# A change to a kernel

A Trainium2 kernel in Tile for eight cores. Each change is traced through the code before it is run; then its result is given, and at the end why.

## The inputs

From the reference program:

~~~python
D_MODEL = 1024
BATCH = 1
SEQ = 256
DEPTH = 1
MEM_LEN = 256
POOL_WIDTH = D_MODEL // 2
POOL_WINDOWS = (2, 4, 8, 16)
POOL_GROUP = POOL_WIDTH // len(POOL_WINDOWS)
ATTN_WIDTH = D_MODEL - POOL_WIDTH
ATTN_HEAD_DIM = 64
ATTN_HEADS = ATTN_WIDTH // ATTN_HEAD_DIM
IN_WIDTH = POOL_WIDTH + 3 * ATTN_WIDTH
MOBA_BLOCK = 256
MOBA_TOPK = 3
Q_CHUNK = 16
XATTN_HEADS = 4
XATTN_HEAD_DIM = D_MODEL // XATTN_HEADS
D_FF = -(-8 * D_MODEL // (3 * 256)) * 256
DEEPNORM_ALPHA = (2.0 * DEPTH) ** 0.25
DEEPNORM_BETA = (8.0 * DEPTH) ** -0.25
LN_EPS = 1e-5
kernel_name = "hymba_pool_moba_deepnorm_layer"
_drawn_inputs = setup_float32
def setup_float32(seed: int = 0) -> dict:
    key = jax.random.key(0)
    ks = jax.random.split(key, 20)
    f32 = jnp.float32
    nrm = lambda k, shape, s: jax.random.normal(k, shape, f32) * s
    L, D = DEPTH, D_MODEL
    return {
        "x": nrm(ks[0], (BATCH, SEQ, D), 1.0),
        "mem": nrm(ks[1], (BATCH, MEM_LEN, D), 1.0),
        "w_in": nrm(ks[2], (L, D, IN_WIDTH), D ** -0.5),
        "w_pool": nrm(ks[3], (L, len(POOL_WINDOWS), POOL_GROUP, POOL_GROUP), POOL_GROUP ** -0.5),
        "pool_scale": 1.0 + nrm(ks[4], (L, POOL_WIDTH), 0.02),
        "w_out": nrm(ks[5], (L, D, D), D ** -0.5 * DEEPNORM_BETA),
        "ln1_g": 1.0 + nrm(ks[6], (L, D), 0.02),
        "ln1_b": nrm(ks[7], (L, D), 0.02),
        "w_xq": nrm(ks[8], (L, D, D), D ** -0.5),
        "w_xkv": nrm(ks[9], (L, D, 2 * D), D ** -0.5),
        "w_xo": nrm(ks[10], (L, D, D), D ** -0.5 * DEEPNORM_BETA),
        "ln2_g": 1.0 + nrm(ks[11], (L, D), 0.02),
        "ln2_b": nrm(ks[12], (L, D), 0.02),
        "w_gate": nrm(ks[13], (L, D, D_FF), D ** -0.5),
        "w_up": nrm(ks[14], (L, D, D_FF), D ** -0.5),
        "w_down": nrm(ks[15], (L, D_FF, D), D_FF ** -0.5 * DEEPNORM_BETA),
        "ln3_g": 1.0 + nrm(ks[16], (L, D), 0.02),
        "ln3_b": nrm(ks[17], (L, D), 0.02),
    }
def setup_float32(seed=0):
    import zlib
    import numpy as np
    out = dict(_drawn_inputs(seed))
    spreads = {}
    factors = {'pool_scale': 8.0,
     'ln1_b': 2.761,
     'ln2_g': 2.728,
     'ln2_b': 2.769,
     'ln3_g': 2.861,
     'ln3_b': 2.874}
    for name, (base, spread) in spreads.items():
        noise = np.random.default_rng([zlib.crc32(name.encode()), seed]).standard_normal(out[name].shape)
        drawn = base * np.exp(spread * noise) if base else spread * noise
        out[name] = __import__('jax').numpy.asarray(drawn.astype(out[name].dtype))
    for name, factor in factors.items():
        out[name] = (out[name] * factor).astype(out[name].dtype)
    return out
def setup_inputs():
    return {k: jnp.asarray(v).astype(jnp.bfloat16) for k, v in setup_float32(0).items()}
~~~

## The kernel

This version passes the check below.

~~~python
import numpy as np
import ml_dtypes
import concourse.bass as bass
from concourse import mybir
BF = mybir.dt.bfloat16
F32 = mybir.dt.float32
ALU = mybir.AluOpType
ACTF = mybir.ActivationFunctionType
AX = mybir.AxisListType
G8 = [list(range(8))]
ALPHA = 2.0 ** 0.25
NEG = -1.0e30
EPS = 1e-5
def input_shard_spec():
    c8 = ("core_a", "core_b", "hbm")
    h4 = ("core_a", "core_b")
    return {
        "w_pool": (None, h4, None, "hbm"),
        "pool_scale": (None, c8),
        "w_xq": (None, None, h4),
        "w_gate": (None, None, c8),
        "w_up": (None, None, c8),
        "w_down": (None, c8, None),
    }
def _core_tables():
    out = np.zeros((8, 128, 640), np.float32)
    t = np.arange(256)
    a_hi = np.float32(np.asarray(ALPHA, np.float32).astype(ml_dtypes.bfloat16))
    a_lo = np.float32(ALPHA) - a_hi
    for c in range(8):
        w = (2, 4, 8, 16)[c // 2]
        d = t[None, :] - t[:, None]
        m = ((d >= 0) & (d < w)) / np.minimum(t + 1, w)[None, :].astype(np.float32)
        m = m - np.eye(256)
        out[c, :, :512] = m.reshape(2, 128, 256).transpose(1, 0, 2).reshape(128, 512)
        sel = np.zeros((256, 32), np.float32)
        for half in range(2):
            for i in range(16):
                sel[c * 32 + 2 * i + half, half * 16 + i] = 1.0
        s2 = sel.reshape(2, 128, 32).transpose(1, 0, 2)
        both = np.stack([s2 * a_hi, s2 * a_lo], axis=2)
        out[c, :, 512:] = both.reshape(128, 128)
    return out.astype(ml_dtypes.bfloat16)
def _const_table():
    eye = np.eye(128, dtype=np.float32)
    a_hi = np.float32(np.asarray(ALPHA, np.float32).astype(ml_dtypes.bfloat16))
    a_lo = np.float32(ALPHA) - a_hi
    p = np.arange(128)
    mask = np.where(p[None, :] <= p[:, None], 0.0, NEG).astype(np.float32)
    z = np.zeros((128, 128), np.float32)
    return np.concatenate([eye, mask, z, mask, eye * a_hi, eye * a_lo], axis=1).astype(ml_dtypes.bfloat16)
def _block_mean():
    p = np.arange(128)
    return ((p[:, None] % 32) == (p[None, :] % 32)).astype(np.float32) * 0.25
def kernel(tc, ins, outs):
    nc = tc.nc
    out = outs[0]
    pid = nc.sync.partition_id()
    x = ins["x"][0]
    mem = ins["mem"][0]
    w_in = ins["w_in"][0]
    w_out = ins["w_out"][0]
    w_xkv = ins["w_xkv"][0]
    t_core = nc.inline_tensor(_core_tables(), name="core_tables")
    t_const = nc.inline_tensor(_const_table(), name="const_table")
    t_blk = nc.inline_tensor(_block_mean(), name="block_mean")
    with tc.sbuf_pool(name="sb", bufs=1) as sb, tc.psum_pool(name="ps", bufs=8) as pp:
        def S(shape, name, dt=BF):
            return sb.tile(shape, dt, name=name)
        def P(shape, dt=F32):
            return pp.tile(shape, dt, name="bank", tag="bank")
        cst = S([128, 768], "cst")
        ident = cst[:, 0:128]
        mask3 = cst[:, 128:512]
        a_hi, a_lo = cst[:, 512:640], cst[:, 640:768]
        blk = S([128, 128], "blk", F32)
        tab = S([128, 640], "tab")
        x_sb = S([128, 2, 1024], "x_sb")
        mem_sb = S([128, 2, 1024], "mem_sb")
        wqk = S([128, 8, 128], "wqk")
        wuv = S([128, 8, 192], "wuv")
        wpool = S([128, 64], "wpool")
        pscale_b = S([64, 1], "pscale_b")
        pscale = S([64, 1], "pscale", F32)
        wout = S([128, 8, 1024], "wout")
        wxk = S([128, 8, 256], "wxk")
        wxv = S([128, 8, 256], "wxv")
        wxq = S([128, 8, 256], "wxq")
        wxo = S([128, 8, 1024], "wxo")
        wg = S([128, 8, 352], "wg")
        wu = S([128, 8, 352], "wu")
        wd = S([128, 3, 1024], "wd")
        gb = [S([128, 256], f"gb{i}") for i in range(6)]
        e1s, e1r = S([128, 8, 32], "e1s"), S([128, 8, 32], "e1r")
        e2s, e2r = S([128, 8, 128], "e2s"), S([128, 8, 128], "e2r")
        e3s, e3r = S([128, 2, 8, 16], "e3s"), S([128, 2, 8, 16], "e3r")
        e4s, e4r = S([128, 256], "e4s"), S([128, 8, 256], "e4r")
        e5s = [S([128, 8, 128], f"e5s{i}") for i in range(2)]
        e5r = [S([128, 8, 128], f"e5r{i}") for i in range(2)]
        e6s, e6r = S([128, 256], "e6s"), S([128, 2048], "e6r")
        zeps, expo = S([128, 2], "zeps", F32), S([128, 1], "expo", F32)
        nc.gpsimd.memset(zeps[:, 0:1], 0.0)
        nc.gpsimd.memset(zeps[:, 1:2], EPS)
        nc.gpsimd.memset(expo[:], -0.5)
        dma = nc.sync.dma_start
        def after(inst, dep):
            tc.add_manual_dep(
                inst.ins, dep.ins.name,
                mybir.DependencyInfo(mybir.DependencyClass.Sync, mybir.DependencyReason.DATA),
                reason="load window",
            )
        dma(out=x_sb[:, 0], in_=x[0:128, :])
        nc.scalar.dma_start(out=cst[:], in_=t_const[:, :])
        dma(out=x_sb[:, 1], in_=x[128:256, :])
        kp = "(k p) n -> p k n"
        with nc.allow_non_contiguous_dma(reason="head columns"):
            dma(out=wqk[:, :, 0:64], in_=w_in[:, bass.ds(pid * 64 + 512, 64)].rearrange(kp, p=128))
            dma(out=wqk[:, :, 64:128], in_=w_in[:, bass.ds(pid * 64 + 1024, 64)].rearrange(kp, p=128))
            dma(out=wuv[:, :, 128:192], in_=w_in[:, bass.ds(pid * 64 + 1536, 64)].rearrange(kp, p=128))
            dma(out=wuv[:, :, 0:128], in_=w_in[:, bass.ds((pid // 2) * 128, 128)].rearrange(kp, p=128))
        dma(out=tab[:], in_=t_core[bass.ds(pid, 1), :, :].rearrange("o p f -> p (o f)"))
        dma(out=wpool[:], in_=ins["w_pool"][0, 0])
        dma(out=pscale_b[:], in_=ins["pool_scale"][0].rearrange("(p o) -> p o", o=1))
        dma(out=wout[0:64], in_=w_out[0:512, :].rearrange("(c p) n -> p c n", p=64))
        dma(out=wout[64:128], in_=w_out[512:1024, :].rearrange("(c p) n -> p c n", p=64))
        dma(out=blk[:], in_=t_blk[:, :])
        for mt in range(2):
            dma(out=mem_sb[:, mt], in_=mem[mt * 128:(mt + 1) * 128, :])
        def gb_load(i, nm):
            src = ins[nm][0].rearrange("(j o c) -> j o c", j=4, o=1).to_broadcast([4, 32, 256])
            return dma(out=gb[i][:], in_=src)
        gb_load(0, "ln1_g")
        gb_load(1, "ln1_b")
        with tc.collective(
            replica_groups=G8,
            shared_outs=[e1r[:], e2r[:], e3r[:], e4r[:], e5r[0][:], e5r[1][:], e6r[:]],
            sems=7,
        ) as cc:
            sems = cc.sems
            A2A = dict(rearrange="R p S f -> S p R f")
            def transposed(src, name):
                dst = S([128, 8, 256], name)
                for tt in range(2):
                    ps = P([128, 8, 128], BF)
                    for k in range(8):
                        nc.tensor.transpose(ps[:, k, :], src[:, tt, k * 128:(k + 1) * 128], ident)
                    for q, eng in ((0, nc.vector.tensor_copy), (1, nc.scalar.copy)):
                        eng(out=dst[:, 4 * q:4 * q + 4, tt * 128:(tt + 1) * 128], in_=ps[:, 4 * q:4 * q + 4, :])
                return dst
            xT = transposed(x_sb, "xT")
            qk_ps = P([128, 256])
            for k in range(8):
                nc.tensor.matmul(qk_ps[:], wqk[:, k, :], xT[:, k, :], start=(k == 0), stop=(k == 7))
            qT, kT = S([64, 256], "qT"), S([64, 256], "kT")
            nc.scalar.mul(qT[:], qk_ps[0:64, :], 0.125)
            nc.vector.tensor_copy(kT[:], qk_ps[64:128, :])
            s_ps = P([128, 384])
            nc.tensor.matmul(s_ps[:], ident, mask3, start=True, stop=True)
            nc.tensor.matmul(s_ps[:, 0:128], qT[:, 0:128], kT[:, 0:128], start=False, stop=True, skip_group_check=True)
            nc.tensor.matmul(s_ps[:, 128:384], qT[:, 128:256], kT[:], start=False, stop=True, skip_group_check=True)
            nm, sm, rs = S([128, 2], "nm", F32), S([128, 2], "sm", F32), S([128, 2], "rs", F32)
            pe, pn = S([128, 384], "pe"), S([128, 384], "pn")
            spans = ((0, 0, 128), (1, 128, 384))
            for i, a, b in spans:
                nc.vector.reduce_max(nm[:, i:i + 1], s_ps[:, a:b], axis=AX.X, negate=True)
                nc.scalar.activation(pe[:, a:b], s_ps[:, a:b], ACTF.Exp, bias=nm[:, i:i + 1], accum_out=sm[:, i:i + 1])
                nc.vector.reciprocal(rs[:, i:i + 1], sm[:, i:i + 1])
                nc.vector.tensor_scalar_mul(pn[:, a:b], pe[:, a:b], rs[:, i:i + 1])
            u_sb, v_sb = S([128, 2, 128], "u_sb"), S([128, 2, 64], "v_sb")
            for tt in range(2):
                uv = P([128, 192])
                for k in range(8):
                    nc.tensor.matmul(uv[:], xT[:, k, tt * 128:(tt + 1) * 128], wuv[:, k, :], start=(k == 0), stop=(k == 7))
                nc.scalar.copy(v_sb[:, tt, :], uv[:, 128:192])
                nc.vector.tensor_copy(u_sb[:, tt, :], uv[:, 0:128])
            pt_ps = P([128, 384], BF)
            for i in range(3):
                nc.tensor.transpose(pt_ps[:, i * 128:(i + 1) * 128], pn[:, i * 128:(i + 1) * 128], ident)
            pt = S([128, 384], "pt")
            nc.vector.tensor_copy(pt[:], pt_ps[:])
            o_ps = P([128, 256])
            nc.tensor.matmul(o_ps[64:128, :], v_sb[:, 0, :], pt[:, 0:256], start=True, stop=True)
            nc.tensor.matmul(o_ps[64:128, 128:256], v_sb[:, 1, :], pt[:, 256:384], start=False, stop=True, skip_group_check=True)
            nc.vector.tensor_copy(pscale[:], pscale_b[:])
            po_ps = P([128, 256])
            nc.tensor.matmul(po_ps[:], u_sb[:, 0, :], tab[:, 0:256], start=True, stop=True)
            nc.tensor.matmul(po_ps[:, 128:256], u_sb[:, 1, :], tab[:, 384:512], start=False, stop=True, skip_group_check=True)
            po = S([128, 256], "po")
            nc.scalar.copy(po[:], po_ps[:])
            mx_ps = P([64, 256])
            nc.tensor.matmul(mx_ps[:], wpool[:], po[:], start=True, stop=True)
            perm = "p (s i h) -> p s h i"
            kw = dict(s=8, h=2)
            e1v = e1s[:].rearrange("p s (h i) -> p s h i", h=2)
            nc.scalar.activation(e1v[0:64], mx_ps[:].rearrange(perm, **kw), ACTF.Copy, scale=pscale[:])
            e1_src = nc.vector.tensor_copy(e1v[64:128], o_ps[64:128, :].rearrange(perm, **kw))
            n = cc.remote_dma_broadcast_einops(e1r[:], e1s[:], remote_sem=sems[0], **A2A)
            cc.wait_inc(sems[0], n, acquire=[e1r[:]])
            hd = pid // 2
            for w, src in (
                (wxk, w_xkv[:, bass.ds(hd * 256, 256)]),
                (wxq, ins["w_xq"][0]),
                (wxv, w_xkv[:, bass.ds(hd * 256 + 1024, 256)]),
            ):
                after(dma(out=w[:], in_=src.rearrange(kp, p=128)), e1_src)
            def rows_ps():
                return P([128, 256])
            r1 = rows_ps()
            for tt in range(2):
                for hl in range(2):
                    lhs = tab[:, 512 + tt * 64 + hl * 32:512 + tt * 64 + hl * 32 + 32]
                    for j in range(4):
                        nc.tensor.matmul(r1[32 * j:32 * j + 32, :], lhs, x_sb[:, tt, j * 256:(j + 1) * 256],
                                         start=(tt == 0 and hl == 0), stop=True, skip_group_check=True)
            for k in range(8):
                for j in range(4):
                    nc.tensor.matmul(r1[32 * j:32 * j + 32, :], e1r[:, k, :], wout[:, k, j * 256:(j + 1) * 256],
                                     start=False, stop=True, skip_group_check=True)
            def layer_norm(ps, i, hout):
                st6 = S([128, 6], f"st6_{i}", F32)
                st = S([128, 2], f"st_{i}", F32)
                var, rstd = S([128, 1], f"var_{i}", F32), S([128, 1], f"rstd_{i}", F32)
                mv = S([128, 2], f"mv_{i}", F32)
                n1 = S([128, 256], f"n1_{i}", F32)
                nc.vector.bn_stats(st6[:], ps[:])
                nc.vector.bn_aggr(st[:], st6[:])
                nc.vector.scalar_tensor_tensor(st[:, 1:2], st[:, 0:1], st[:, 0:1], st[:, 1:2], ALU.mult, ALU.add)
                mps = P([128, 2])
                nc.tensor.matmul(mps[:], blk[:], st[:], start=True, stop=True)
                nc.vector.tensor_tensor(mv[:], mps[:], zeps[:], ALU.add)
                nc.vector.scalar_tensor_tensor(var[:], mv[:, 0:1], mv[:, 0:1], mv[:, 1:2], ALU.mult, ALU.subtract, reverse1=True)
                nc.gpsimd.tensor_tensor(rstd[:], var[:], expo[:], ALU.pow)
                nc.vector.scalar_tensor_tensor(n1[:], ps[:], mv[:, 0:1], gb[2 * i][:], ALU.subtract, ALU.mult)
                return nc.vector.scalar_tensor_tensor(hout[:], n1[:], rstd[:], gb[2 * i + 1][:], ALU.mult, ALU.add)
            h1 = S([128, 256], "h1")
            layer_norm(r1, 0, h1)
            def transpose_rows(h):
                ps = P([128, 2, 128], BF)
                for hf in range(2):
                    nc.tensor.transpose(ps[:, hf, :], h[:, hf * 128:(hf + 1) * 128], ident)
                return ps
            h1t = transpose_rows(h1)
            h1t_h = h1t[:].rearrange("p f (j h i) -> p h (f j) i", j=4, h=2)
            e2v = e2s[:].rearrange("p (d h) (k i) -> p h d k i", h=2, k=8)
            for half, eng in ((0, nc.vector.tensor_copy), (1, nc.scalar.copy)):
                for d in range(4):
                    e2_src = eng(out=e2v[:, half, d], in_=h1t_h[:, half])
            n = cc.remote_dma_broadcast_einops(e2r[:], e2s[:], remote_sem=sems[1], **A2A)
            cc.wait_inc(sems[1], n, acquire=[e2r[:]])
            for q in range(4):
                after(dma(out=wxo[:, 2 * q:2 * q + 2, :], in_=ins["w_xo"][0][q * 256:(q + 1) * 256, :].rearrange(kp, p=128)), e2_src)
            for i, nm_ in ((2, "ln2_g"), (3, "ln2_b")):
                after(gb_load(i, nm_), e2_src)
            memT = transposed(mem_sb, "memT")
            xkT, xv = S([128, 2, 256], "xkT"), S([128, 2, 256], "xv")
            for dc in range(2):
                ps = P([128, 256])
                for k in range(8):
                    nc.tensor.matmul(ps[:], wxk[:, k, dc * 128:(dc + 1) * 128], memT[:, k, :], start=(k == 0), stop=(k == 7))
                nc.scalar.copy(xkT[:, dc, :], ps[:])
            for mt in range(2):
                ps = P([128, 256])
                for k in range(8):
                    nc.tensor.matmul(ps[:], memT[:, k, mt * 128:(mt + 1) * 128], wxv[:, k, :], start=(k == 0), stop=(k == 7))
                nc.scalar.copy(xv[:, mt, :], ps[:])
            xqT = S([128, 2, 128], "xqT")
            q_ps = [P([128, 128]) for _ in range(2)]
            for dc in range(2):
                for f in range(2):
                    for j in range(4):
                        kk = f * 4 + j
                        nc.tensor.matmul(q_ps[dc][:], wxq[:, 2 * j + f, dc * 128:(dc + 1) * 128],
                                         e2r[:, :, kk * 16:(kk + 1) * 16], start=(kk == 0), stop=(kk == 7))
                if dc == 0:
                    nc.scalar.mul(xqT[:, dc, :], q_ps[dc][:], 1.0 / 16)
                else:
                    nc.vector.tensor_scalar_mul(xqT[:, dc, :], q_ps[dc][:], 1.0 / 16)
            xs_ps = P([128, 256])
            for dc in range(2):
                nc.tensor.matmul(xs_ps[:], xqT[:, dc, :], xkT[:, dc, :], start=(dc == 0), stop=(dc == 1))
            xnm, xsm, xrs = S([128, 1], "xnm", F32), S([128, 1], "xsm", F32), S([128, 1], "xrs", F32)
            xpe, xpn = S([128, 256], "xpe"), S([128, 256], "xpn")
            nc.vector.reduce_max(xnm[:], xs_ps[:], axis=AX.X, negate=True)
            nc.scalar.activation(xpe[:], xs_ps[:], ACTF.Exp, bias=xnm[:], accum_out=xsm[:])
            nc.vector.reciprocal(xrs[:], xsm[:])
            nc.vector.tensor_scalar_mul(xpn[:], xpe[:], xrs[:])
            xpt_ps = P([128, 2, 128], BF)
            for mc in range(2):
                nc.tensor.transpose(xpt_ps[:, mc, :], xpn[:, mc * 128:(mc + 1) * 128], ident)
            xpt = S([128, 2, 128], "xpt")
            nc.vector.tensor_copy(xpt[:], xpt_ps[:])
            xo_ps = P([128, 2, 128])
            for dc in range(2):
                for mc in range(2):
                    nc.tensor.matmul(xo_ps[:, dc, :], xv[:, mc, dc * 128:(dc + 1) * 128], xpt[:, mc, :],
                                     start=(mc == 0), stop=(mc == 1))
            e3_src = nc.vector.tensor_copy(
                e3s[:].rearrange("p d r i -> p (d r i)"), xo_ps[:].rearrange("p d t -> p (d t)"))
            n = cc.remote_dma_broadcast_einops(e3r[:], e3s[:], remote_sem=sems[2], rearrange="R p d S i -> S p d R i")
            cc.wait_inc(sems[2], n, acquire=[e3r[:]])
            for w, nm_ in ((wg, "w_gate"), (wu, "w_up")):
                after(dma(out=w[:], in_=ins[nm_][0].rearrange(kp, p=128)), e3_src)
            wdn = ins["w_down"][0]
            after(dma(out=wd[:, 0:2, :], in_=wdn[0:256, :].rearrange(kp, p=128)), e3_src)
            after(dma(out=wd[0:96, 2, :], in_=wdn[256:352, :]), e3_src)
            for i, nm_ in ((4, "ln3_g"), (5, "ln3_b")):
                after(gb_load(i, nm_), e3_src)
            r2 = rows_ps()
            nc.tensor.matmul(r2[:], a_hi, h1[:], start=True, stop=True, skip_group_check=True)
            nc.tensor.matmul(r2[:], a_lo, h1[:], start=False, stop=True, skip_group_check=True)
            e3v = e3r[:].rearrange("p c r i -> p c (r i)")
            for hh in range(4):
                for dc in range(2):
                    for j in range(4):
                        nc.tensor.matmul(r2[32 * j:32 * j + 32, :], e3v[:, dc, hh * 32:(hh + 1) * 32], wxo[:, hh * 2 + dc, j * 256:(j + 1) * 256],
                                         start=False, stop=True, skip_group_check=True)
            h2 = S([128, 256], "h2")
            layer_norm(r2, 1, h2)
            h2t = transpose_rows(h2)
            nc.vector.tensor_copy(e4s[:], h2t[:].rearrange("p f t -> p (f t)"))
            n = cc.remote_dma_broadcast_einops(e4r[:], e4s[:], remote_sem=sems[3], repeat="R p f -> S p R f")
            cc.wait_inc(sems[3], n, acquire=[e4r[:]])
            act = S([128, 3, 256], "act")
            for ft in range(3):
                fw = 128 if ft < 2 else 96
                pair = []
                for w in (wg, wu):
                    ps = P([128, 256])
                    for f in range(2):
                        for j in range(4):
                            kk = f * 4 + j
                            nc.tensor.matmul(ps[0:fw, :], w[:, 2 * j + f, ft * 128:ft * 128 + fw],
                                             e4r[:, :, kk * 32:(kk + 1) * 32], start=(kk == 0), stop=(kk == 7))
                    pair.append(ps)
                sg = S([128, 256], f"sg{ft}", F32)
                nc.scalar.activation(sg[0:fw, :], pair[0][0:fw, :], ACTF.Silu)
                nc.vector.tensor_tensor(act[0:fw, ft, :], sg[0:fw, :], pair[1][0:fw, :], ALU.mult)
            for half in range(2):
                for c4 in range(4):
                    ch = half * 4 + c4
                    ps = P([128, 256])
                    for ft in range(3):
                        fw = 128 if ft < 2 else 96
                        nc.tensor.matmul(ps[:], wd[0:fw, ft, ch * 128:(ch + 1) * 128], act[0:fw, ft, :],
                                         start=(ft == 0), stop=(ft == 2))
                    dst = e5s[half][:, :, c4 * 32:(c4 + 1) * 32]
                    src = ps[:].rearrange("p (r t) -> p r t", r=8)
                    if c4 % 2:
                        nc.scalar.copy(dst, src)
                    else:
                        nc.vector.tensor_copy(dst, src)
                n = cc.remote_dma_broadcast_einops(e5r[half][:], e5s[half][:], remote_sem=sems[4 + half], **A2A)
                cc.wait_inc(sems[4 + half], n, acquire=[e5r[half][:]])
            r3 = rows_ps()
            nc.tensor.matmul(r3[:], a_hi, h2[:], start=True, stop=True, skip_group_check=True)
            nc.tensor.matmul(r3[:], a_lo, h2[:], start=False, stop=True, skip_group_check=True)
            for half in range(2):
                for r in range(8):
                    for c2 in range(2):
                        for jj in range(2):
                            j = half * 2 + jj
                            c4 = jj * 2 + c2
                            nc.tensor.matmul(r3[32 * j:32 * j + 32, c2 * 128:(c2 + 1) * 128],
                                             e5r[half][:, r, c4 * 32:(c4 + 1) * 32], ident,
                                             start=False, stop=True, skip_group_check=True)
            layer_norm(r3, 2, e6s)
            n = cc.remote_dma_broadcast_einops(
                e6r[:], e6s[:], remote_sem=sems[6], repeat="R (j h a) c -> S (R a) (j h c)", sizes=dict(j=4, h=2))
            cc.wait_inc(sems[6], n, acquire=[e6r[:]])
        ov = out[0].rearrange("(p h) (j c) -> p h j c", h=2, j=4)
        fv = e6r[:].rearrange("p (j h c) -> p h j c", j=4, h=2)
        for half, eng in ((0, nc.sync), (1, nc.scalar)):
            eng.dma_start(out=ov[:, half], in_=fv[:, half])
~~~

## The check

Each version is built for the chip and then run in the instruction-level simulator with its race detector on. The run must end, and the outputs must be finite and agree with the reference within bounds. A version can fail by a data race, a semaphore race, a deadlock, NaN or inf, wrong values, a read of memory that it has not written, or a refusal by the build. The simulator fills memory that was never written with NaN and refuses most reads of bytes that still belong to an earlier tile. Tile gives a tile its slot at its first write; tiles of one tag take their slots in the order in which the code first writes them, while other ready work may be reordered; a deadlock over slots is found when the kernel is built.

## Change 1, to the kernel above

~~~diff
--- before.py
+++ after.py
@@ -4,11 +4,14 @@
 from concourse import mybir
 BF = mybir.dt.bfloat16
 F32 = mybir.dt.float32
+F32R = mybir.dt.float32r
 ALU = mybir.AluOpType
 ACTF = mybir.ActivationFunctionType
 AX = mybir.AxisListType
 G8 = [list(range(8))]
 ALPHA = 2.0 ** 0.25
+A_HI = float(np.asarray(ALPHA, np.float32).astype(ml_dtypes.bfloat16))
+A_LO = ALPHA - A_HI
 NEG = -1.0e30
 EPS = 1e-5
 def input_shard_spec():
@@ -25,8 +28,6 @@
 def _core_tables():
     out = np.zeros((8, 128, 640), np.float32)
     t = np.arange(256)
-    a_hi = np.float32(np.asarray(ALPHA, np.float32).astype(ml_dtypes.bfloat16))
-    a_lo = np.float32(ALPHA) - a_hi
     for c in range(8):
         w = (2, 4, 8, 16)[c // 2]
         d = t[None, :] - t[:, None]
@@ -38,20 +39,9 @@
             for i in range(16):
                 sel[c * 32 + 2 * i + half, half * 16 + i] = 1.0
         s2 = sel.reshape(2, 128, 32).transpose(1, 0, 2)
-        both = np.stack([s2 * a_hi, s2 * a_lo], axis=2)
+        both = np.stack([s2 * A_HI, s2 * A_LO], axis=2)
         out[c, :, 512:] = both.reshape(128, 128)
     return out.astype(ml_dtypes.bfloat16)
-def _const_table():
-    eye = np.eye(128, dtype=np.float32)
-    a_hi = np.float32(np.asarray(ALPHA, np.float32).astype(ml_dtypes.bfloat16))
-    a_lo = np.float32(ALPHA) - a_hi
-    p = np.arange(128)
-    mask = np.where(p[None, :] <= p[:, None], 0.0, NEG).astype(np.float32)
-    z = np.zeros((128, 128), np.float32)
-    return np.concatenate([eye, mask, z, mask, eye * a_hi, eye * a_lo], axis=1).astype(ml_dtypes.bfloat16)
-def _block_mean():
-    p = np.arange(128)
-    return ((p[:, None] % 32) == (p[None, :] % 32)).astype(np.float32) * 0.25
 def kernel(tc, ins, outs):
     nc = tc.nc
     out = outs[0]
@@ -62,18 +52,37 @@
     w_out = ins["w_out"][0]
     w_xkv = ins["w_xkv"][0]
     t_core = nc.inline_tensor(_core_tables(), name="core_tables")
-    t_const = nc.inline_tensor(_const_table(), name="const_table")
-    t_blk = nc.inline_tensor(_block_mean(), name="block_mean")
     with tc.sbuf_pool(name="sb", bufs=1) as sb, tc.psum_pool(name="ps", bufs=8) as pp:
         def S(shape, name, dt=BF):
             return sb.tile(shape, dt, name=name)
         def P(shape, dt=F32):
             return pp.tile(shape, dt, name="bank", tag="bank")
-        cst = S([128, 768], "cst")
-        ident = cst[:, 0:128]
-        mask3 = cst[:, 128:512]
-        a_hi, a_lo = cst[:, 512:640], cst[:, 640:768]
-        blk = S([128, 128], "blk", F32)
+        ident_t, mask, perm_t = S([128, 128], "ident"), S([128, 128], "mask"), S([128, 128], "perm")
+        ahi_t, alo_t = S([128, 128], "ahi"), S([128, 128], "alo")
+        blk, b32 = S([128, 128], "blk", F32R), S([128, 32], "b32", F32)
+        ones1, eps2 = S([1, 128], "ones1", F32), S([1, 4], "eps2", F32)
+        signs = S([128, 2], "signs", F32)
+        expo = S([128, 1], "expo", F32)
+        ident, a_hi, a_lo = ident_t[:], ahi_t[:], alo_t[:]
+        g = nc.gpsimd
+        g.memset(ident, 1.0)
+        g.affine_select(ident, ident, pattern=[[-1, 128]], base=0, channel_multiplier=1, compare_op=ALU.is_equal, fill=0.0)
+        g.memset(mask[:], 0.0)
+        g.affine_select(mask[:], mask[:], pattern=[[-1, 128]], base=0, channel_multiplier=1, compare_op=ALU.is_ge, fill=NEG)
+        g.tensor_copy(perm_t[:].rearrange("p (h j i) -> p h j i", h=2, j=4), ident.rearrange("p (j h i) -> p h j i", j=4, h=2))
+        g.tensor_scalar_mul(a_hi, ident, A_HI)
+        g.tensor_scalar_mul(a_lo, ident, A_LO)
+        g.tensor_tensor(b32[:], ident[:, 0:32], ident[:, 32:64], ALU.add)
+        g.tensor_tensor(b32[:], b32[:], ident[:, 64:96], ALU.add)
+        g.tensor_tensor(b32[:], b32[:], ident[:, 96:128], ALU.add)
+        for j in range(4):
+            nc.vector.tensor_scalar_mul(blk[:, 32 * j:32 * j + 32], b32[:], 0.25)
+        g.memset(ones1[:], 1.0)
+        g.memset(eps2[:], 0.0)
+        g.memset(eps2[:, 2:3], EPS)
+        g.memset(signs[:, 0:1], 1.0)
+        g.memset(signs[:, 1:2], -1.0)
+        g.memset(expo[:], -0.5)
         tab = S([128, 640], "tab")
         x_sb = S([128, 2, 1024], "x_sb")
         mem_sb = S([128, 2, 1024], "mem_sb")
@@ -98,10 +107,6 @@
         e5s = [S([128, 8, 128], f"e5s{i}") for i in range(2)]
         e5r = [S([128, 8, 128], f"e5r{i}") for i in range(2)]
         e6s, e6r = S([128, 256], "e6s"), S([128, 2048], "e6r")
-        zeps, expo = S([128, 2], "zeps", F32), S([128, 1], "expo", F32)
-        nc.gpsimd.memset(zeps[:, 0:1], 0.0)
-        nc.gpsimd.memset(zeps[:, 1:2], EPS)
-        nc.gpsimd.memset(expo[:], -0.5)
         dma = nc.sync.dma_start
         def after(inst, dep):
             tc.add_manual_dep(
@@ -109,9 +114,9 @@
                 mybir.DependencyInfo(mybir.DependencyClass.Sync, mybir.DependencyReason.DATA),
                 reason="load window",
             )
-        dma(out=x_sb[:, 0], in_=x[0:128, :])
-        nc.scalar.dma_start(out=cst[:], in_=t_const[:, :])
-        dma(out=x_sb[:, 1], in_=x[128:256, :])
+        for tt in range(2):
+            for q in range(2):
+                dma(out=x_sb[:, tt, q * 512:(q + 1) * 512], in_=x[tt * 128:(tt + 1) * 128, q * 512:(q + 1) * 512])
         kp = "(k p) n -> p k n"
         with nc.allow_non_contiguous_dma(reason="head columns"):
             dma(out=wqk[:, :, 0:64], in_=w_in[:, bass.ds(pid * 64 + 512, 64)].rearrange(kp, p=128))
@@ -121,16 +126,13 @@
         dma(out=tab[:], in_=t_core[bass.ds(pid, 1), :, :].rearrange("o p f -> p (o f)"))
         dma(out=wpool[:], in_=ins["w_pool"][0, 0])
         dma(out=pscale_b[:], in_=ins["pool_scale"][0].rearrange("(p o) -> p o", o=1))
-        dma(out=wout[0:64], in_=w_out[0:512, :].rearrange("(c p) n -> p c n", p=64))
-        dma(out=wout[64:128], in_=w_out[512:1024, :].rearrange("(c p) n -> p c n", p=64))
-        dma(out=blk[:], in_=t_blk[:, :])
-        for mt in range(2):
-            dma(out=mem_sb[:, mt], in_=mem[mt * 128:(mt + 1) * 128, :])
+        for q in range(4):
+            for hf in range(2):
+                dma(out=wout[64 * hf:64 * hf + 64, 2 * q:2 * q + 2],
+                    in_=w_out[512 * hf + 128 * q:512 * hf + 128 * q + 128, :].rearrange("(c p) n -> p c n", p=64))
         def gb_load(i, nm):
             src = ins[nm][0].rearrange("(j o c) -> j o c", j=4, o=1).to_broadcast([4, 32, 256])
             return dma(out=gb[i][:], in_=src)
-        gb_load(0, "ln1_g")
-        gb_load(1, "ln1_b")
         with tc.collective(
             replica_groups=G8,
             shared_outs=[e1r[:], e2r[:], e3r[:], e4r[:], e5r[0][:], e5r[1][:], e6r[:]],
@@ -141,29 +143,29 @@
             def transposed(src, name):
                 dst = S([128, 8, 256], name)
                 for tt in range(2):
-                    ps = P([128, 8, 128], BF)
-                    for k in range(8):
-                        nc.tensor.transpose(ps[:, k, :], src[:, tt, k * 128:(k + 1) * 128], ident)
                     for q, eng in ((0, nc.vector.tensor_copy), (1, nc.scalar.copy)):
-                        eng(out=dst[:, 4 * q:4 * q + 4, tt * 128:(tt + 1) * 128], in_=ps[:, 4 * q:4 * q + 4, :])
+                        ps = P([128, 4, 128], BF)
+                        for k in range(4):
+                            nc.tensor.transpose(ps[:, k, :], src[:, tt, (4 * q + k) * 128:(4 * q + k + 1) * 128], ident)
+                        eng(out=dst[:, 4 * q:4 * q + 4, tt * 128:(tt + 1) * 128], in_=ps[:])
                 return dst
             xT = transposed(x_sb, "xT")
-            qk_ps = P([128, 256])
+            q0_ps, k0_ps = P([128, 256]), P([128, 256])
             for k in range(8):
-                nc.tensor.matmul(qk_ps[:], wqk[:, k, :], xT[:, k, :], start=(k == 0), stop=(k == 7))
+                nc.tensor.matmul(q0_ps[0:64, :], wqk[:, k, 0:64], xT[:, k, :], start=(k == 0), stop=(k == 7))
+                nc.tensor.matmul(k0_ps[64:128, :], wqk[:, k, 64:128], xT[:, k, :], start=(k == 0), stop=(k == 7))
             qT, kT = S([64, 256], "qT"), S([64, 256], "kT")
-            nc.scalar.mul(qT[:], qk_ps[0:64, :], 0.125)
-            nc.vector.tensor_copy(kT[:], qk_ps[64:128, :])
-            s_ps = P([128, 384])
-            nc.tensor.matmul(s_ps[:], ident, mask3, start=True, stop=True)
-            nc.tensor.matmul(s_ps[:, 0:128], qT[:, 0:128], kT[:, 0:128], start=False, stop=True, skip_group_check=True)
-            nc.tensor.matmul(s_ps[:, 128:384], qT[:, 128:256], kT[:], start=False, stop=True, skip_group_check=True)
+            nc.scalar.mul(qT[:], q0_ps[0:64, :], 0.125)
+            nc.vector.tensor_copy(kT[:], k0_ps[64:128, :])
             nm, sm, rs = S([128, 2], "nm", F32), S([128, 2], "sm", F32), S([128, 2], "rs", F32)
             pe, pn = S([128, 384], "pe"), S([128, 384], "pn")
             spans = ((0, 0, 128), (1, 128, 384))
             for i, a, b in spans:
-                nc.vector.reduce_max(nm[:, i:i + 1], s_ps[:, a:b], axis=AX.X, negate=True)
-                nc.scalar.activation(pe[:, a:b], s_ps[:, a:b], ACTF.Exp, bias=nm[:, i:i + 1], accum_out=sm[:, i:i + 1])
+                s_ps = P([128, b - a])
+                nc.tensor.matmul(s_ps[:, b - a - 128:b - a], ident, mask[:], start=True, stop=True)
+                nc.tensor.matmul(s_ps[:], qT[:, i * 128:(i + 1) * 128], kT[:, 0:b - a], start=False, stop=True, skip_group_check=True)
+                nc.vector.reduce_max(nm[:, i:i + 1], s_ps[:], axis=AX.X, negate=True)
+                nc.scalar.activation(pe[:, a:b], s_ps[:], ACTF.Exp, bias=nm[:, i:i + 1], accum_out=sm[:, i:i + 1])
                 nc.vector.reciprocal(rs[:, i:i + 1], sm[:, i:i + 1])
                 nc.vector.tensor_scalar_mul(pn[:, a:b], pe[:, a:b], rs[:, i:i + 1])
             u_sb, v_sb = S([128, 2, 128], "u_sb"), S([128, 2, 64], "v_sb")
@@ -197,12 +199,17 @@
             n = cc.remote_dma_broadcast_einops(e1r[:], e1s[:], remote_sem=sems[0], **A2A)
             cc.wait_inc(sems[0], n, acquire=[e1r[:]])
             hd = pid // 2
+            for mt in range(2):
+                after(dma(out=mem_sb[:, mt], in_=mem[mt * 128:(mt + 1) * 128, :]), e1_src)
             for w, src in (
                 (wxk, w_xkv[:, bass.ds(hd * 256, 256)]),
                 (wxq, ins["w_xq"][0]),
                 (wxv, w_xkv[:, bass.ds(hd * 256 + 1024, 256)]),
             ):
                 after(dma(out=w[:], in_=src.rearrange(kp, p=128)), e1_src)
+                if w is wxk:
+                    after(gb_load(0, "ln1_g"), e1_src)
+                    after(gb_load(1, "ln1_b"), e1_src)
             def rows_ps():
                 return P([128, 256])
             r1 = rows_ps()
@@ -218,33 +225,36 @@
                                      start=False, stop=True, skip_group_check=True)
             def layer_norm(ps, i, hout):
                 st6 = S([128, 6], f"st6_{i}", F32)
-                st = S([128, 2], f"st_{i}", F32)
+                st = S([128, 4], f"st_{i}", F32R)
+                g.memset(st[:], 0.0)
+                ag = S([128, 2], f"ag_{i}", F32)
                 var, rstd = S([128, 1], f"var_{i}", F32), S([128, 1], f"rstd_{i}", F32)
-                mv = S([128, 2], f"mv_{i}", F32)
                 n1 = S([128, 256], f"n1_{i}", F32)
+                mv = P([128, 4])
+                nc.tensor.matmul(mv[:], ones1[:], eps2[:], start=True, stop=True)
                 nc.vector.bn_stats(st6[:], ps[:])
-                nc.vector.bn_aggr(st[:], st6[:])
-                nc.vector.scalar_tensor_tensor(st[:, 1:2], st[:, 0:1], st[:, 0:1], st[:, 1:2], ALU.mult, ALU.add)
-                mps = P([128, 2])
-                nc.tensor.matmul(mps[:], blk[:], st[:], start=True, stop=True)
-                nc.vector.tensor_tensor(mv[:], mps[:], zeps[:], ALU.add)
-                nc.vector.scalar_tensor_tensor(var[:], mv[:, 0:1], mv[:, 0:1], mv[:, 1:2], ALU.mult, ALU.subtract, reverse1=True)
+                nc.vector.bn_aggr(ag[:], st6[:])
+                nc.vector.tensor_tensor(st[:, 0:2], ag[:, 0:1].to_broadcast([128, 2]), signs[:], ALU.mult)
+                nc.vector.scalar_tensor_tensor(st[:, 2:3], ag[:, 0:1], ag[:, 0:1], ag[:, 1:2], ALU.mult, ALU.add)
+                nc.tensor.matmul(mv[:], blk[:], st[:], start=False, stop=True, skip_group_check=True)
+                nc.vector.tensor_scalar(var[:], mv[:, 0:1], mv[:, 1:2], mv[:, 2:3], ALU.mult, ALU.add)
                 nc.gpsimd.tensor_tensor(rstd[:], var[:], expo[:], ALU.pow)
                 nc.vector.scalar_tensor_tensor(n1[:], ps[:], mv[:, 0:1], gb[2 * i][:], ALU.subtract, ALU.mult)
                 return nc.vector.scalar_tensor_tensor(hout[:], n1[:], rstd[:], gb[2 * i + 1][:], ALU.mult, ALU.add)
             h1 = S([128, 256], "h1")
             layer_norm(r1, 0, h1)
-            def transpose_rows(h):
-                ps = P([128, 2, 128], BF)
+            def transpose_rows(h, ident):
+                pss = []
                 for hf in range(2):
-                    nc.tensor.transpose(ps[:, hf, :], h[:, hf * 128:(hf + 1) * 128], ident)
-                return ps
-            h1t = transpose_rows(h1)
-            h1t_h = h1t[:].rearrange("p f (j h i) -> p h (f j) i", j=4, h=2)
-            e2v = e2s[:].rearrange("p (d h) (k i) -> p h d k i", h=2, k=8)
-            for half, eng in ((0, nc.vector.tensor_copy), (1, nc.scalar.copy)):
-                for d in range(4):
-                    e2_src = eng(out=e2v[:, half, d], in_=h1t_h[:, half])
+                    ps = P([128, 128], BF)
+                    nc.tensor.transpose(ps[:], h[:, hf * 128:(hf + 1) * 128], ident)
+                    pss.append(ps)
+                return pss
+            h1t = transpose_rows(h1, perm_t[:])
+            e2v = e2s[:].rearrange("p (d h) (f k) -> p d h f k", h=2, f=2)
+            for f, eng in ((1, nc.scalar.copy), (0, nc.vector.tensor_copy)):
+                e2_src = eng(out=e2v[:, :, :, f, :],
+                             in_=h1t[f][:].rearrange("p (o h k) -> p o h k", o=1, h=2).to_broadcast([128, 4, 2, 64]))
             n = cc.remote_dma_broadcast_einops(e2r[:], e2s[:], remote_sem=sems[1], **A2A)
             cc.wait_inc(sems[1], n, acquire=[e2r[:]])
             for q in range(4):
@@ -316,8 +326,9 @@
                                          start=False, stop=True, skip_group_check=True)
             h2 = S([128, 256], "h2")
             layer_norm(r2, 1, h2)
-            h2t = transpose_rows(h2)
-            nc.vector.tensor_copy(e4s[:], h2t[:].rearrange("p f t -> p (f t)"))
+            h2t = transpose_rows(h2, ident)
+            nc.scalar.copy(e4s[:, 128:256], h2t[1][:])
+            nc.vector.tensor_copy(e4s[:, 0:128], h2t[0][:])
             n = cc.remote_dma_broadcast_einops(e4r[:], e4s[:], remote_sem=sems[3], repeat="R p f -> S p R f")
             cc.wait_inc(sems[3], n, acquire=[e4r[:]])
             act = S([128, 3, 256], "act")
~~~

### Trace

1. The diff in order.
   - Constants: `F32R`, `A_HI` and `A_LO` become module values; `_const_table`, `_block_mean` and their DRAM tensors go.
   - On-chip building of `ident`, `mask`, `perm`, `ahi`, `alo`, `blk`, `b32`, `ones1`, `eps2`, `signs`, `expo`.
   - `x` loads in four pieces, `wout` in eight; `mem` and `ln1` loads move behind `e1_src`.
   - `transposed` takes one bank per four transposes; q and k split into two banks; scores get one bank per span.
   - `layer_norm`: the mean matmul becomes float32r, accumulating onto an epsilon seed, with `mv` in PSUM.
   - `transpose_rows` returns two banks; the e2 and e4 copies are rewritten.

2. Constants. `g.affine_select(ident, ...)` evaluates p − i. At p=0 only i=0 keeps 1.0, at p=64 only i=64, at p=127 only i=127; the rest get 0.0. The mask keeps 0 where p − i ≥ 0 and puts NEG above the diagonal, as the removed `np.where` did. `b32` adds four 32-column slices of `ident`: row 70 has its one at column 70, slice 64:96, so `b32[70,6]=1`. `blk[:, 32j+6]` is then 0.25 for all j, which is `p % 32 == m % 32`. `a_hi` holds a bf16-exact value, and `a_lo` is rounded to bf16 as before. The Trainium skill's GPSIMD page warns that consecutive Pool instructions are not a barrier between cores; each chain here is partition-local, and Tile adds waits from tile accesses in any case.

3. Names. `cst`, `mask3`, `zeps`, `t_const` and `t_blk` have no remaining reader: the mask is read as `mask[:]`, epsilon through `eps2`, and `a_hi`/`a_lo` are rebound. The string `perm` does not collide with `perm_t`. `g` is not reassigned before `layer_norm` calls it.

4. Loads. `x_sb[:, tt, q*512:...]` covers columns 0:512 and 512:1024 of both halves. For `wout`, q=0, hf=0 takes rows 0:128 into c=0,1; q=2, hf=1 takes rows 768:896 into partitions 64:128, c=4,5; q=3, hf=1 takes rows 896:1024 into c=6,7. All match the old map. `mem_sb` is read in `memT`, and `gb[0]`, `gb[1]` in the first norm, both later in the code than their loads. `e1_src` does not depend on either, so the added edges form no cycle.

5. Input transposes. Each tile is 4×128 bf16, 1 KiB. q=0 writes k 0..3, q=1 takes source columns from 512. The destination slices cover eight chunks for each tt. Closed.

6. q and k. `q0_ps[0:64]` and `k0_ps[64:128]` are separate tiles, hence separate banks, so the interleaved groups cannot clear each other's bits. Both outputs start at legal column positions, 0 and 64. Only the written partitions are read.

7. Scores. For i=1 the tile is [128,256], and the starting matmul writes only columns 128:256. Do columns 0:128 accumulate onto junk? By the Trainium skill's PSUM page, `first_mm` clears the bits of the whole bank over the written quadrants, and a later matmul overwrites where a bit is clear. So columns 0:128 take q·k alone, and 128:256 add to the mask. For i=0 the starting matmul covers all 128 columns. Every column that `reduce_max` reads is written.

8. Norm, seed and sums. `ones1` [1,128] against `eps2` [1,4] gives 0, 0, EPS, 0 on all 128 partitions with start=True. `st` is memset over four columns, then columns 0:2 become mean and −mean, and column 2 mean²+var; column 3 stays 0. All of it is initialised, and the overlapping writes are ordered by Tile. `blk` and `st` are both float32r, so the operands agree, and each producer writes a float32r tile. The second matmul covers the same four columns with bits set, so it adds: mean, −mean, E[x²]+EPS, 0.

9. Norm, bank use. K=1 and K=128 matmuls write one bank; can they run together and collide? The second needs `st`, which follows `bn_stats`, `bn_aggr` and two more DVE instructions, while the seed depends only on constants and is traced directly behind the row matmuls, ahead of that chain. The first is far ahead of the second. The page on PSUM names collisions between different row tiles in flight together; here `ones1` and `blk` both start at partition 0, so the two matmuls are on one row tile.

10. Norm, reads. `tensor_scalar(var, mv0, mv1, mv2, mult, add)` gives mean·(−mean)+E[x²]+EPS, which is variance plus epsilon. Are three PSUM operands illegal? The skill limits tensor inputs from PSUM to one and says pointer scalars do not count; both scalars are fp32. `n1` takes `ps` as its only PSUM tensor and `mv[:,0:1]` as a scalar. The pow on GpSimd reads SBUF `var` and `expo`. Any float32r rounding is relative to a mean that is small beside the spread, so cancellation is mild. The skill gives no precise float32r width.

11. Permuted transpose. `perm_t` column (h,j,i) is `ident` column (j,h,i), with i=16. The skill gives a transpose as `in.T @ identity`, so a permutation in that place reorders output columns: column h·64+j·16+i holds row j·32+h·16+i. The bf16 values pass exactly. Each output has 128 bf16 elements at unit step, so the pairs are aligned.

12. The e2 layout. The old index was d·2+h, then (f·4+j)·16+i. The new one writes slot d·2+h at f·64+k with k=j·16+i, which is identical. Source [128,1,2,64] is broadcast to [128,4,2,64], matching the destination. For d=0,h=0,f=0 it fills 0:64; for d=3,h=1,f=1, slot 7, 64:128. All 1024 elements are written before the broadcast. `e2_src` now ends as the vector copy, which only times loads; Tile tracks both writers of `e2s` for the send.

13. The e4 copies write 0:128 and 128:256 from separate banks, the old order.

14. PSUM slots. In the norms the new stretch holds the row tile and `mv`, then two transpose tiles, two of eight at a time. q/k and scores hold a few at a time. Slots are taken in code order, and no tile is held waiting for eight or more later ones, so no cycle forms. SBUF changes by under a few KiB.

15. Weighing. No race, uninitialised read or index fault appears. The riskiest new access is the float32r accumulation onto the seed with PSUM scalars; `start=False` over exactly the seeded columns and the pointer-scalar rule close it. What remains is builder acceptance of float32r on the memset and of the permuted identity, where the printed lines show matching dtypes. The forecast is a pass.

Verdict before the run: it passes the check (chance of passing: 79 in 100).

### Result

The version was refused by the build.

~~~text
AssertionError: memset: ap has dtype dt.float32r, which MEMSET cannot write (the compiler back end fails NEFF generation with NCC_IXCG864, an ISA check); memset a float32 bitcast of the access pattern instead, ap.bitcast(dt.float32), which fills it with the constant's float32 bits (a float32r matmul truncates the low 12 mantissa bits of whatever the tile holds)
~~~

## Trying a fix

The message says that a memset was given an access pattern of dtype `dt.float32r`, which MEMSET cannot write. Step 15 left acceptance of float32r on the memset open as a remaining risk, but treated matching dtypes as enough. The line is `g.memset(st[:], 0.0)` in `layer_norm`: change 1 made `st` an `F32R` tile of four columns and added this memset, because the later vector instructions write only columns 0:3 and the matmul reads column 3 too. The other new memsets write bf16 or `F32` tiles, and `blk`, the other `F32R` tile, is filled by `nc.vector.tensor_scalar_mul`, so no second memset has the slip. A repair can zero column 3 while `st` stays float32r for `blk`. The message names the way: memset the float32 bitcast. The pattern of 0.0 is all zero bits, so truncating 12 mantissa bits changes nothing.

~~~diff
--- before.py
+++ after.py
@@ -227,5 +227,5 @@
                 st6 = S([128, 6], f"st6_{i}", F32)
                 st = S([128, 4], f"st_{i}", F32R)
-                g.memset(st[:], 0.0)
+                g.memset(st[:].bitcast(F32), 0.0)
                 ag = S([128, 2], f"ag_{i}", F32)
                 var, rstd = S([128, 1], f"var_{i}", F32), S([128, 1], f"rstd_{i}", F32)
~~~

The bitcast keeps the same four columns and 16 bytes per partition, so column 3 is still initialised and Tile still sees the write to `st`. No space or bank count changes. The risk is a second refusal that this one hid: the producer of a float32r operand may be required to be float32r, and the memset now writes float32. The message recommends this form, so that risk is moderate; the float32r rounding of the means is a smaller one. Chance of passing: 77 in 100.

The patched version passed the check.

The run confirms that the memset through the float32 bitcast is accepted and that no second fault lay behind it for this check; the patched version was not run on a chip. The patch cures the fault: column 3 is still zeroed, `st` stays float32r, and no part of the change or overlap is given up. A bitcast memset of `st[:, 3:4]` alone should also do, but was not tried.

## Why change 1 failed

An instruction must be able to write the dtype of the access pattern that it is given as output, and MEMSET cannot write float32r; the rule comes from the build's message. The earlier kernel was protected because it had no float32r tile: `st` was `F32` with two columns, `bn_aggr` wrote both before `scalar_tensor_tensor` rewrote the second, and no padding had to be filled.

On a chip. The build refuses this version, so no program exists and nothing reaches a chip.

The trace in hindsight. Step 8 went wrong. It says "each producer writes a float32r tile", which takes a matching dtype as proof that each producer may write it. It asked whether the bytes were initialised, not whether a memset may write that dtype. Step 15 saw the place and weighed it with "the printed lines show matching dtypes", which is no evidence about an instruction's legal output dtypes.

The printed code offered a hint: the writes into `blk` and the data writes into `st` are all arithmetic instructions, and this is the only memset of a float32r tile. Knowing MEMSET's output dtypes would have settled it.

The permuted identity that step 11 relied on stands in the patched version, which passed.

To carry over. When a change turns a tile into float32r, check each instruction that writes it for that output dtype, memsets for padding columns included; a memset can write such a tile through a float32 bitcast of the access pattern.
